# A change to a kernel

A Trainium2 kernel in raw Bass. Each change is traced through the code before it is run; then its result is given, and at the end why.

## The inputs

From the reference program:

~~~python
D_MODEL = 1024
BATCH = 1
SEQ = 512
DEPTH = 2
MLA_HEADS = 8
QK_NOPE_DIM = 64
QK_ROPE_DIM = 32
V_HEAD_DIM = 64
Q_LORA_RANK = 384
KV_LORA_RANK = 256
ROPE_THETA = 10000.0
Q_BLOCK = 128
MLA_WIDTH = MLA_HEADS * V_HEAD_DIM
POOL_WINDOWS = (2, 4, 8, 16)
POOL_GROUP_DIM = 64
POOL_WIDTH = len(POOL_WINDOWS) * POOL_GROUP_DIM
SG_HEADS = 4
SG_HEAD_DIM = 64
SG_WIDTH = SG_HEADS * SG_HEAD_DIM
SG_CHUNK = 128
D_MIX = MLA_WIDTH + POOL_WIDTH + SG_WIDTH
IN_COLS = Q_LORA_RANK + KV_LORA_RANK + QK_ROPE_DIM + POOL_WIDTH + 2 * SG_WIDTH
D_FF = -(-(8 * D_MODEL) // (3 * 256)) * 256
EPS = 1e-6
GRID_W = 64
CTX_LEN = 256
N_EVEN = (DEPTH + 1) // 2
N_ODD = DEPTH // 2
H_A = 4
DK_A = 128
DV_A = 128
H_B = 4
DK_B = 64
DV_B = 128
CONV_W = 3
CHUNK = 32
MIX_W = H_A * DV_A + H_B * DV_B
N_HEADS_C = 8
N_KV_C = 2
GROUP_C = N_HEADS_C // N_KV_C
HEAD_DIM = 128
AXIS_DIM = HEAD_DIM // 2
D_QKV_C = (N_HEADS_C + 2 * N_KV_C) * HEAD_DIM
D_FF_2 = ((8 * D_MODEL // 3 + 255) // 256) * 256
def setup_inputs(seed=0):
    out = dict(first_inputs(seed))
    for name, value in second_inputs(seed + 1).items():
        if name != "x":
            out[name + "_2"] = value
    return out
def setup_inputs(seed=0):
    import zlib
    import numpy as np
    out = dict(_drawn_inputs(seed))
    spreads = {}
    factors = {'q_norm': 8.0,
     'kv_norm': 6.834,
     'norm_g_2': 2.742,
     'hgrn_lb_2': 4.798,
     'ab_out_g_2': 8.0,
     'attn_qk_g_2': 8.0}
    for name, (base, spread) in spreads.items():
        noise = np.random.default_rng([zlib.crc32(name.encode()), seed]).standard_normal(out[name].shape)
        drawn = base * np.exp(spread * noise) if base else spread * noise
        out[name] = __import__('jax').numpy.asarray(drawn.astype(out[name].dtype))
    for name, factor in factors.items():
        out[name] = (out[name] * factor).astype(out[name].dtype)
    return out
~~~

## The kernel

This version passes the check below. Parts that the changes do not touch are left out, as marked.

~~~python
from contextlib import ExitStack, contextmanager
import numpy as np
import concourse.bass as bass
from concourse import mybir
F32 = mybir.dt.float32
F32R = mybir.dt.float32r
I32 = mybir.dt.int32
ALU = mybir.AluOpType
ACT = mybir.ActivationFunctionType
AX = mybir.AxisListType
P = 128
T = 512
TC = 256
D = 1024
KD = D // P
DEPTH = 2
EPS = 1e-6
QL, KVL, ROPE, POOLW, SGW = 384, 256, 32, 256, 256
# ... lines 19 to 29 left out
HA = 4
# ... lines 31 to 34 left out
    def did(self, engine, *names):
        self.n[engine] = self.n.get(engine, 0) + 1
        self.also(engine, *names)
        return 1
# ... lines 39 to 42 left out
    def at(self, engine, name, i=None):
        marks, bodies = self.known
        if not marks:
            return 1
        n, loop = marks[engine, name]
        if loop is None:
            return n
        body, times = bodies[engine, loop]
        return n + (times - 1 if i is None else i) * body
# ... lines 52 to 66 left out
    def turns(self, engine, handle, name, times, done=0):
# ... lines 68 to 75 left out
def tables():
    cols = {}
# ... lines 78 to 86 left out
    col = np.zeros((P, 4))
# ... lines 88 to 93 left out
    row, column = (t // 64).astype(np.float32), (t % 64).astype(np.float32)
# ... lines 95 to 107 left out
    same = s // CHUNK == q // CHUNK
# ... lines 109 to 117 left out
    gates = np.zeros((P, P))
# ... lines 119 to 123 left out
    at, parts = {}, []
    for name, a in cols.items():
        a = np.ascontiguousarray(a, np.float32)
        at[name] = (sum(x.shape[1] for x in parts), a.shape[1])
        parts.append(a)
    return np.concatenate(parts, axis=1), at
def build(nc, a, out, scratch, known):
    tally = Tally(known)
    did, at, now = tally.did, tally.at, tally.now
    ctx = ExitStack()
    with ctx:
# ... lines 135 to 146 left out
        def lay(start, *wanted):
            made = []
            for name, shape, dtype in wanted:
                made.append(place(name, shape, dtype, start))
                start += (size(shape) + 31) // 32 * 32
            return (*made, start)
# ... lines 153 to 157 left out
        sq = keep("sq", [P, 2, T])
        ht = keep("ht", [P, 2, T])
        rstd = keep("rstd", [P, T])
        ncol, eps = keep("ncol", [P, 40]), keep("eps", [P, 1])
        ident, ones = keep("ident", [P, P]), keep("ones", [P, P])
# ... lines 163 to 172 left out
        conv, g_ab, g_qk, gate_b = keep("conv", [P, 3, 4]), keep("g_ab", [P, KD]), keep("g_qk", [P, 2]), keep("gate_b", [16, 1])
        mlast = keep("mlast", [64, 1])
        dec = keep("dec", [P, 2, 4])
        arena = cursor[0]
        pool_inv, trig, stage = lay(arena, ("pool_inv", [P, 2, T], F32), ("trig", [P, T], F32))
        krope, end = lay(stage, ("krope", [P, T], F32))
        ug, vg, end = lay(end, ("ug", [P, 2, T], F32), ("vg", [P, 4, SGW], F32))
        latents = end
        cqH, cqL, ckH, ckL, end = lay(end, ("cqH", [P, 3, T], F32R), ("cqL", [P, 3, T], F32R),
                                      ("ckH", [P, 2, T], F32R), ("ckL", [P, 2, T], F32R))
        latq, latkv, vend = lay(end, ("latq", [P, 3, T], F32), ("latkv", [P, 2, T], F32))
        vtok, _ = lay(end, ("vtok", [P, 4, NH * VD], F32))
        pm, pt0, send = lay(vend, ("pm", [P, 4, T], F32), ("pt0", [P, 4, T], F32))
        pt1, _ = lay(latents, ("pt1", [P, 4, T], F32))
        pt = (pt0, pt1)
        prow, vstage = lay(vend, ("prow", [P, 2, T + 2 * PAD], F32))
        pw, pd, vr, _ = lay(vstage, ("pw", [P, 2, T + 2 * PAD], F32), ("pd", [P, 2, T], F32), ("vr", [P, 16], F32))
        vsq, _ = lay(vstage, ("vsq", [P, 4 * SGW], F32))
        qT, kend = lay(send, ("qT", [P, NH, T], F32))
        kT, end1 = lay(kend, ("kT", [P, NH, T], F32))
        posi, posf, posn, _ = lay(send, ("posi", [P, T], I32), ("posf", [P, T], F32), ("posn", [P, T], F32))
        smx, _ = lay(end1, ("smx", [P, 4, 4], F32))
        FH, FL, silu, _ = lay(stage, ("FH", [P, QUARTERS[0], T], F32R), ("FL", [P, QUARTERS[0], T], F32R), ("silu", [P, 2, T], F32))
        w_s, w_sT, b_s, w_p, sgrow, _ = lay(stage + 76 * 1024, ("w_s", [P, 4, P], F32), ("w_sT", [P, 4, P], F32), ("b_s", [1, 4 * P], F32),
                                            ("w_p", [P, 2, P], F32), ("sgrow", [P, SGW], F32))
        kc, vc, carryA, carryB, lasting = lay(arena, ("kc", [P, 2, TC], F32), ("vc", [P, 2, 2 * P], F32),
                                              ("carryA", [P, 2, HA, P], F32), ("carryB", [P, 2, 2, 2 * P], F32))
        run32, run128, see, hide, place_, gates, lasting2 = lay(
            lasting, ("run32", [P, T], F32), ("run128", [P, T], F32), ("see", [P, 2, P], F32), ("hide", [P, 2, P], F32),
            ("place", [P, 8, P], F32), ("gates", [P, P], F32))
        place_r, _ = lay(lasting2 - size([P, P]) - size([P, 8, P]), ("place_r", [P, 8, P], F32R))
        silu1, _ = lay(arena, ("silu1", [P, 2, T], F32))
        FH1, FL1, ctxend = lay(lasting2, ("FH1", [P, QUARTERS[0], T], F32R), ("FL1", [P, QUARTERS[0], T], F32R))
        cH, cL, ctxT1, _ = lay(lasting2, ("cH", [P, KD, TC], F32R), ("cL", [P, KD, TC], F32R), ("ctxT1", [P, KD, TC], F32))
        ctxin2, _ = lay(lasting2, ("ctxin2", [P, 2, D], F32))
        ctxin, _ = lay(stage + 76 * 1024, ("ctxin", [P, 2, D], F32))
# ... lines 209 to 211 left out
        class Latent:
            def __init__(self):
# ... lines 214 to 216 left out
                fr = lambda name, *shape: (f"t_{name}", [P, *shape], F32R)
                self.qa, self.ga, self.gb, s0, s1, self.va, self.vb, self.qb, self.kb, self.bg, last = lay(
                    lasting2, f("qa", HA, N), f("ga", HA, N), f("gb", HA, N), f("s0", HA, N), f("s1", HA, N), f("va", N // P, 4 * P),
                    f("vb", N // P, HA, P + 4), f("qb", 2, N), f("kb", 2, N), f("bg", N))
                self.s = (s0, s1)
                part = lasting2 + 3 * size([P, HA, N])
                whole = part + 2 * size([P, HA, N])
                self.braw, _ = lay(last, f("braw", HA, N + 2))
# ... lines 225 to 231 stand in the diff
                self.states, logs = [], inner
                for z in range(2):
                    states, logs = lay(logs, f(f"states{z}", TC // CHUNK + 1, P))
# ... lines 235 to 242 stand in the diff
                self.FH, self.FL, e = lay(lasting2, fr("FH", QUARTERS[0], N), fr("FL", QUARTERS[0], N))
                assert e <= part
                self.silu = ht
                self.y2, _ = lay(adaend, f("y2", KD, N))
        class Pass:
            def __init__(self, n, N, start):
                self.n, self.N = n, N
                f = lambda name, *shape: (f"{n}_{name}", [P, *shape], F32)
                fr = lambda name, *shape: (f"{n}_{name}", [P, *shape], F32R)
# ... lines 252 to 254 left out
        class ContextPass:
            def __init__(self):
# ... lines 257 to 259 left out
                fr = lambda name, *shape: (f"c_{name}", [P, *shape], F32R)
# ... lines 261 to 266 left out
                part = ctxend + 3 * size([P, HA, N])
# ... lines 268 to 279 left out
                self.cs, self.st = (cs0, cs1), (self.st0, self.st1)
                self.FH, self.FL, self.silu, e = lay(h_region, fr("FH", QUARTERS[0], N), fr("FL", QUARTERS[0], N), f("silu", 2, N))
                assert e <= h_region + 14 * 1024
                self.y2, _ = lay(PT_.last, f("y2", KD, N))
                self.nH, self.nL, _ = lay(lowest, fr("nH", KD, N), fr("nL", KD, N))
                self.kH, self.kL, e = lay(arena + size([P, 2, TC]) + size([P, 2, 2 * P]), fr("kH", KD, N), fr("kL", KD, N))
                assert e <= lasting2
# ... lines 287 to 292 stand in the diff
        j_y, _ = lay(j_end, ("j_y", [P, KD, T], F32))
        PM = Pass("m", T, lasting)
        xin, _ = lay(latents, ("xin", [P, 4, D], F32))
        xtok, _ = lay(lasting + 28 * 1024, ("xtok", [P, 4, D], F32))
        gdiag, _ = lay(arena, ("gdiag", [P, KD, P], F32))
        G = [ctx.enter_context(nc.psum_tensor(f"G{i}", [P, 512], F32)) for i in range(4)]
        S = [ctx.enter_context(nc.psum_tensor(f"S{i}", [P, 512], F32)) for i in range(2)]
        M = [ctx.enter_context(nc.psum_tensor(f"M{i}", [P, 512], F32)) for i in range(2)]
# ... lines 301 to 303 left out
        pe_done, act_done, dve_done = sem("pe_done"), sem("act_done"), sem("dve_done")
        raw_loaded = [[sem(f"raw_loaded{b}_{part}") for part in range(2)] for b in range(2)]
# ... lines 306 to 330 left out
        for name, n, cols in names:
# ... lines 332 to 368 left out
        UNITS = 4 * HA
# ... lines 370 to 377 left out
        def _(sp):
# ... lines 379 to 390 left out
            def modulation(c):
# ... lines 392 to 399 left out
                rows = a["ada_w_2"][l][KD // 2 * P * (h % 2):KD // 2 * P * (h % 2 + 1), block * 4 * P:block * 4 * P + 4 * P]
# ... lines 401 to 460 left out
            def first_block_weights(l):
# ... lines 462 to 468 left out
                rows = w.rearrange("(k p) m -> p k m", p=P)
# ... lines 470 to 586 left out
        def _(act):
            def here():
                return now("act")
# ... lines 590 to 608 left out
            def root(n, count, width, bank=M[0]):
                if n in ("t.n2", "m.n2", "m.n1"):
                    act.wait_ge(pe_done, at("pe", f"{n}.sq{KD - 1}"))
                    nc.scalar.activation(rstd[0:1, :], M[0][0:1, :], ACT.Copy).then_inc(act_done, did("act", f"{n}.row"))
                act.wait_ge(pe_done, at("pe", f"{n}.sum"))
                if root_before[0]:
                    act.wait_ge(pe_done, at("pe", root_before[0]))
                nc.scalar.activation(bank[:, 0:count], bank[:, 0:count], ACT.Sqrt, bias=eps[:, 0:1], scale=1.0 / width).then_inc(act_done, did("act", f"{n}.root"))
                root_before[0] = f"{n}.bc"
# ... lines 618 to 812 left out
            def context_recurrence():
                ps, N = PC, TC
                ig, lf, mm_, bl, ra, rb, wi, wk, em = (t[0:64, :] for t in ps.rows)
# ... lines 816 to 944 left out
            def latent_columns():
                ps, n = PT_, "t"
                c = first["t.ab"]
                def evict(dst, name, j, bank, func=ACT.Copy, **kw):
                    act.wait_ge(pe_done, at("pe", f"t.{name}{j}"))
                    nc.scalar.activation(dst[:, j, :], bank[:, :], func, **kw).then_inc(act_done, did("act", f"t.{name}{j}"))
# ... lines 951 to 983 left out
                act.wait_ge(pe_done, at("pe", "t.bg"))
                nc.scalar.activation(ps.bg[0:16, :], S[0][0:16, :], ACT.Identity, bias=gate_b[:, 0:1]).then_inc(act_done, did("act", "t.bg"))
                hi(c + 14)
                act.wait_ge(ctx_out, 16)
                for d in range(2):
                    for j in range(HA):
                        act.wait_ge(pe_done, at("pe", f"t.af{d}.{j}"))
# ... lines 991 to 996 stand in the diff
                    for j in range(count):
                        t, bank = first_tile[q] + j, G[(first_unit[q] + j) % 2]
# ... lines 999 to 1007 left out
                        next(between, None)
                for _ in between:
# ... lines 1010 to 1016 stand in the diff
                    else:
                        act.wait_ge(act_done, at("act", f"t.k1.{HA - 1}"))
                    for d in range(2):
                        nc.scalar.activation(ps.logs[:, h % 2, d, :], ps.s[d][:, h, :], ACT.Ln, bias=ones[:, 0:1], scale=lbn[:, d, h:h + 1])\
                            .then_inc(act_done, did("act", f"t.log{h}"))
                def decays(u):
                    e1, e2 = (ht[:, i, u % 2 * TC:u % 2 * TC + TC] for i in range(2))
                    act.wait_ge(dve_done, at("dve", f"t.A{u}.x"))
                    nc.scalar.activation(e2, e1, ACT.Exp, scale=-1.0).then_inc(act_done, did("act", f"t.A{u}.e2"))
                    nc.scalar.activation(ps.steps[:, u % 4, :], ps.steps[:, u % 4, :], ACT.Exp).then_inc(act_done, did("act", f"t.A{u}.step"))
                    act.wait_ge(act_done, at("act", f"t.A{u}.e2"))
                    nc.scalar.activation(e1, e1, ACT.Exp).then_inc(act_done, did("act", f"t.A{u}.e1"))
                def keys(u):
# ... lines 1030 to 1032 left out
                    nc.scalar.activation(rstd[:, 0:TC], G[2][:, 0:TC], ACT.Copy).then_inc(act_done, did("act", f"t.A{u}.kt"))
                logs(0)
                for s in range(-2, UNITS + 2):
                    if 0 <= s < UNITS:
                        keys(s)
                    if s % 4 == 1 and s // 4 + 1 < HA:
                        logs(s // 4 + 1)
                    if s + 2 < UNITS:
# ... lines 1041 to 1065 stand in the diff
                        h, d, p, half, _ = unit(u)
                        act.wait_ge(dve_done, at("dve", f"t.B{u}.x"))
                        if u == 0:
                            act.wait_ge(dve_done, at("dve", "t.colA"))
                        for q in range(2):
# ... lines 1071 to 1090 stand in the diff
                    nc.scalar.activation(hH[:, k, :], ht[:, k % 2, :], ACT.Copy).then_inc(act_done, did("act", f"t.m.H{k}"))
            def key_values():
# ... lines 1093 to 1104 left out
                for g in range(2):
                    act.wait_ge(pe_done, at("pe", "k.k1"))
                    nc.scalar.activation(kc[:, g, :], S[0][:, g * TC:g * TC + TC], ACT.Copy).then_inc(act_done, did("act", f"k.k{g}"))
                hi(c + 3)
                for k in range(TC // P):
                    act.wait_ge(pe_done, at("pe", "k.v1"))
                    nc.scalar.activation(vc[:, k, :], S[1][:, k * 2 * P:k * 2 * P + 2 * P], ACT.Copy).then_inc(act_done, did("act", f"k.v{k}"))
                yield
                act.wait_ge(act_done, at("act", "k.k1"))
                act.wait_ge(dve_done, at("dve", f"k.n1.L{KD - 1}"))
                nc.scalar.activation(sq[:, 0, :], kc[:, :, :].rearrange("p g t -> p (g t)"), ACT.Square).then_inc(act_done, did("act", "k.nk.sq"))
# ... lines 1116 to 1118 left out
            def projected(n, y, N, K, after=()):
                c = first[f"{n}.o"]
                for k in range(K):
                    act.wait_ge(pe_done, at("pe", f"{n}.o{k}"))
                    nc.scalar.activation(y[:, k, :], G[k % 4][:, 0:N], ACT.Copy).then_inc(act_done, did("act", f"{n}.y{k}"))
# ... lines 1124 to 1226 left out
        def _(dve):
            V = nc.vector
            def here():
                return now("dve")
# ... lines 1231 to 1530 left out
                def own(ins, name):
                    return ins.then_inc(dve_done, did("dve", f"c.{name}"))
# ... lines 1533 to 1570 left out
            def context_recurrence():
                ps, N, nsc, nch = PC, TC, PC.sc, PC.ch
                def own(ins, name):
                    return ins.then_inc(dve_done, did("dve", f"c.{name}"))
# ... lines 1575 to 1657 left out
                own(V.tensor_copy(ig, S[0][0:64, 0:N]), "ig")
                own(V.tensor_copy(lf, S[0][64:128, 0:N]), "fr")
# ... lines 1660 to 1664 left out
                own(V.tensor_scalar(em, em, 1.0, None, ALU.add), "onef")
                yield
                dve.wait_ge(act_done, at("act", "c.lnf"))
                own(V.scalar_tensor_tensor(lf, lf, 0.0, em, ALU.min, ALU.subtract), "lf")
# ... lines 1669 to 1675 left out
                own(V.tensor_tensor(ra, ig, bl, ALU.subtract), "ra")
                own(V.tensor_tensor(rb, bl, mrow, ALU.subtract), "rb")
                dve.wait_ge(dve_done, here())
                for d in range(2):
                    r = slice(32 * d, 32 * d + 32)
                    for t in range(nsc):
# ... lines 1682 to 1684 left out
                        end = q * P if d else q * P + P - 1
                        own(V.tensor_scalar(wi[r, cut], rb[r, cut], prev, None, ALU.add), f"wi{d}{t}")
                        own(V.tensor_scalar(wk[r, cut], ra[r, cut], rb[r, end:end + 1], None, ALU.add), "wk")
# ... lines 1688 to 1760 left out
                gates_of = lambda k: ps.ga[:, k, :] if k < HA else ps.gb[:, k - HA, :]
# ... lines 1762 to 1817 left out
            def second_half(ps, x, p, between=iter(())):
# ... lines 1819 to 1822 left out
                if n == "m":
                    added_sums("m.y2")
                    roots("m.y2")
                    for t in range(4):
                        for half in range(2):
# ... lines 1828 to 1830 left out
                            V.scalar_tensor_tensor(o, OUT[t][half][:, :], ncol[:, t:t + 1], o, ALU.mult, ALU.add).then_inc(dve_done, did("dve", f"out.{t}{half}"))
                else:
                    added(n, 2, ps.y2, x, gain(p, 3), N)
            def own(ins, name):
                return ins.then_inc(dve_done, did("dve", f"t.{name}"))
            def latent_columns():
# ... lines 1837 to 1870 left out
                tokens(ps.vb, "bv", 0)
                tokens(ps.vb, "bv", 1)
# ... lines 1873 to 1878 stand in the diff
                    for j in range(count):
                        t, bank = first_tile[q] + j, G[(first_unit[q] + j) % 2]
                        dve.wait_ge(act_done, at("act", f"c.silu{t}"))
                        dve.wait_ge(dve_done, here())
                        up, gate = bank[:, TC:2 * TC], ps.silu[:, t % 2, :]
                        V.tensor_tensor(ps.FH[:, j, :], gate, up, ALU.mult).then_inc(dve_done, did("dve", f"c.FH{t}"))
                        V.tensor_tensor(gate, gate, up, ALU.mult).then_inc(dve_done, did("dve", f"c.hf{t}"))
                        dve.wait_ge(dve_done, here())
                        V.tensor_tensor(ps.FL[:, j, :], gate, ps.FH[:, j, :].bitcast(F32), ALU.subtract).then_inc(dve_done, did("dve", f"c.FL{t}"))
# ... lines 1888 to 1901 left out
            def latent_recurrence():
# ... lines 1903 to 1910 left out
                def decays(u):
                    h, d, p, half, cut = unit(u)
                    b, e1, steps, mids = ps.logs[:, h % 2, d, cut], e1_of(u), ps.steps[:, u % 4, :], ps.mids[:, d, :]
                    way = slice(None, None, -1) if d else slice(None)
# ... lines 1915 to 1963 left out
                for s in range(-2, UNITS + 2):
# ... lines 1965 to 1968 left out
                    if 0 <= s < UNITS:
                        seen_a(s)
                    if s + 2 < UNITS:
                        decays(s + 2)
                    if 0 <= s + 1 < UNITS:
                        decayed(s + 1)
# ... lines 1975 to 2020 stand in the diff
                x_of = lambda u: ht[:, 0, u % 2 * TC:u % 2 * TC + TC]
                st_of = lambda u: ht[:, 1, u % 2 * TC:u % 2 * TC + TC]
                def weights_b(u):
                    h, d, p, half, cut = unit(u)
                    rows, x = places(h), x_of(u)
                    dve.wait_ge(pe_done, at("pe", f"t.B{u}.rows"))
# ... lines 2027 to 2040 left out
                def states_b(u):
                    h, d, p, half, _ = unit(u)
                    rows, cs, carry = places(h), ps.cs[u % 2], carryB[:, d, h // 2, 0:P + 1]
# ... lines 2044 to 2051 left out
                def sums_b(u):
                    h, d, p, half, _ = unit(u)
                    bank, dcol, ways = M[u % 2][:, :].rearrange("p (q c) -> p q c", q=2), ps.dcol[:, u % 2, :], ps.ways[:, h % 2, :, :]
# ... lines 2055 to 2062 left out
                    for q in range(2):
                        way = ways[:, 2 * half + q, :]
# ... lines 2065 to 2077 left out
                for s in range(UNITS + 3):
# ... lines 2079 to 2081 left out
                    if 0 <= s - 1 < UNITS:
                        states_b(s - 1)
                    if 0 <= s - 2 < UNITS:
                        sums_b(s - 2)
                    if s < UNITS:
# ... lines 2087 to 2103 stand in the diff
                for k in range(KD):
                    dve.wait_ge(pe_done, at("pe", f"t.hb{k}"))
                    if k >= 2:
                        dve.wait_ge(dve_done, at("dve", f"t.m.L{k - 2}"))
                    own(V.tensor_tensor(ht[:, k % 2, :], gates_of(k), (*G, *S, *M)[k][:, :], ALU.mult), f"h{k}")
# ... lines 2109 to 2111 left out
            def key_values():
# ... lines 2113 to 2124 left out
                dve.wait_ge(act_done, at("act", "k.nk.root"))
                dve.wait_ge(dve_done, here())
                V.reciprocal(ncol[:, 0:4], M[0][:, 0:4]).then_inc(dve_done, did("dve", "k.nk.rec"))
# ... lines 2128 to 2145 left out
            def crossed(i, b):
# ... lines 2147 to 2149 left out
                V.tensor_tensor(ht[:, b, :], G[2 + b][:, :], sin2[:, :], ALU.mult).then_inc(dve_done, did("dve", f"m.rs{g}"))
# ... lines 2151 to 2180 left out
            for s in range(4 * NH + 4):
# ... lines 2182 to 2187 left out
                if s < 4 * NH:
                    dve.wait_ge(pe_done, at("pe", f"m.scM{s}"))
                    dve.wait_ge(dve_done, here())
                    col = jcol[:, s % 4, :]
# ... lines 2192 to 2201 left out
                if 1 <= s <= 4 * NH:
                    q = s - 1
                    col = jcol[:, q % 4, :]
# ... lines 2205 to 2223 left out
        def _(pe):
# ... lines 2225 to 2272 left out
            def column_sums(n, K, cols, bank, col, mark):
                for k in range(K):
                    if k:
                        keep_busy(n, 1)
                    pe.wait_ge(act_done, at("act", mark(k)))
                    for t in range(cols // P):
                        last = mm(bank[:, col + t:col + t + 1], sq[:, k % 2 if K > 1 else col // (cols // P) % 2, t * P:t * P + P], ones[:, 0:1],
                                  start=(k == 0 and t == 0), stop=(k == K - 1 and t == cols // P - 1))
                    last.then_inc(pe_done, did("pe", mark(k)))
# ... lines 2282 to 2304 left out
            def feature_sums(n, K, cols=T):
                keep_busy(n, 8)
                if stats_before[0]:
                    pe.wait_ge(dve_done, at("dve", stats_before[0]))
                if n in ADDED:
                    added_columns(n, K, cols)
                elif n in ROWS:
                    for k in range(K):
                        row_sums(n, k)
                        if n != "m.n2":
                            keep_busy(n, 1)
                        elif k < KD - 1:
                            turned_residual(k)
                    row_columns(n)
                    if n == "m.n2":
                        turned_residual(KD - 1)
                else:
                    column_sums(n, K, cols, M[0], 0, lambda k: f"{n}.sq{k}")
                    tally.also("pe", f"{n}.sum")
                stats_before[0] = f"{n}.rec"
            def spread_roots(n, cols=T):
                keep_busy(n, 2)
                pe.wait_ge(dve_done, at("dve", f"{n}.rec"))
                to_all(M[1][:, 0:cols], 0).then_inc(pe_done, did("pe", f"{n}.bc"))
# ... lines 2329 to 2671 left out
            def context_recurrence():
# ... lines 2673 to 2731 left out
                ra, wk = (t[0:64, :] for t in (ps.rows[4], ps.rows[7]))
# ... lines 2733 to 2859 left out
            def latent_recurrence():
# ... lines 2861 to 2903 left out
                for s in range(-2, UNITS + 2):
                    if 0 <= s - 1 < UNITS:
                        pairs_a(s - 1)
                    if 0 <= s - 2 < UNITS:
                        out_a(s - 2)
                    if 0 <= s < UNITS:
# ... lines 2910 to 2930 stand in the diff
                def rows_b(u):
                    h, d, p, half, cut = unit(u)
                    rows, to_rows = places(h), place_r[:, 4 * d + h, :]
                    if u:
                        pe.wait_ge(dve_done, at("dve", f"t.B{u - 1}.st"))
                    else:
                        pe.wait_ge(dve_done, at("dve", "t.colE"))
# ... lines 2938 to 2942 left out
                    last.then_inc(pe_done, did("pe", f"t.B{u}.rows"))
                def pairs_b(u):
                    h, d, p, half, _ = unit(u)
                    rows = places(h)
                    pe.wait_ge(dve_done, at("dve", f"t.B{u}.kw"))
# ... lines 2948 to 2952 left out
                def out_b(u):
                    h, d, p, half, _ = unit(u)
                    rows, st, qw, cs = places(h), pieces(ht[:, 1, :], u), queries[u % 3], ps.cs[u % 2]
                    pe.wait_ge(dve_done, at("dve", f"t.B{u}.c"))
                    pe.wait_ge(dve_done, at("dve", f"t.B{u}.st"))
                    if u >= 2:
                        pe.wait_ge(dve_done, at("dve", f"t.B{u - 2}.way"))
# ... lines 2960 to 2965 left out
                def turned_b(u):
# ... lines 2967 to 2969 left out
                    pe.wait_ge(dve_done, at("dve", f"t.B{u}.way"))
# ... lines 2971 to 2973 left out
                    for q in range(2):
                        o = p * TC + q * P
# ... lines 2976 to 2981 stand in the diff
                        out_b(s - 2)
                    if 0 <= s - 3 < UNITS:
                        turned_b(s - 3)
# ... lines 2985 to 2994 stand in the diff
                for k, bank in enumerate((*G, *S, *M)):
                    to_all(bank[:, :], k * 4).then_inc(pe_done, did("pe", f"t.hb{k}"))
                tally.also("pe", "t.h.bc")
            def key_values():
# ... lines 2999 to 3019 left out
                pe.wait_ge(act_done, at("act", "k.nk.sq"))
# ... lines 3021 to 3026 left out
                pe.wait_ge(dve_done, at("dve", "k.nk.rec"))
# ... lines 3028 to 3061 left out
            def final_sums():
                pe.wait_ge(dve_done, at("dve", f"c.h{KD - 1}"))
                feature_sums("fin", KD)
# ... lines 3065 to 3071 stand in the diff
            second_half(PT_, key_values())
# ... lines 3073 to 3084 left out
            def head_roots(i):
                pe.wait_ge(dve_done, at("dve", f"m.p{i}.rec"))
# ... lines 3087 to 3214 left out
    table, at = tables()
# ... lines 3216 to 3225 left out
    _, known = program(({}, {}))
# ... lines 3227 to 3229 left out
~~~

## The check

Each version is built for the chip and then run in the instruction-level simulator with its race detector on. The run must end, and the outputs must be finite and agree with the reference within bounds. A version can fail by a data race, a semaphore race, a deadlock, NaN or inf, wrong values, a read of memory that it has not written, or a refusal by the build. The simulator fills memory that was never written with NaN and refuses most reads of bytes that still belong to an earlier tile. The race detector takes semaphore waits and drains, with what follows from them, as order. Queue order serves between TensorE's matmuls and transposes, except in the row-tile case below; on another engine it does not order a compute instruction's write after an earlier compute instruction's read, whatever the distance. It also counts as data races, when nothing orders them, two engines on one PSUM bank and 32-partition quadrant, reads included; two matmuls from different row tiles of one tiling mode into one bank and quadrant; and two Pool instructions in which different Q7 cores both read or both write the same 16 partitions, the cores being counted from each operand's start partition. A wait on an engine's compute instruction covers its earlier compute instructions. Most reads of SBUF or PSUM bytes last written under another tensor's name are refused, padding included.

## Change 1, to the kernel above

~~~diff
--- before.py
+++ after.py
@@ -225,7 +225,6 @@
                 self.ob, _ = lay(whole, f("ob", HA, N))
                 self.y, _ = lay(whole, f("y", KD, N))
                 self.last, self.part = last, part
-                *self.rows, _ = lay(part, *[f(x, N) for x in ("ig", "lf", "m", "bl", "ra", "rb", "wi", "wk")])
                 row = size([P, N])
                 self.both = [lay(part + k * row, fr(x, N))[0] for k, x in ((0, "rb_both"), (1, "wi_both"))]
                 inner = h_region + 14 * 1024
@@ -235,8 +234,8 @@
                     self.states.append(states)
                 self.logs, self.mids, self.steps, e = lay(logs, f("logs", 2, 2, N), f("mids", 2, N // CHUNK + 2), f("steps", 4, TC // CHUNK))
                 assert e <= h_region + 2 * size([P, KD, T]), (e, h_region)
-                self.em, self.colA, self.colW, self.colE, self.ktb, self.kw, cs0, cs1, self.dcol, self.ways, e = lay(
-                    inner, f("em", N), f("colA", N // P, 64), f("colW", N // P, 64), f("colE", N // P, 64), f("ktb", 2, N), f("kw", 2, 64),
+                self.colA, self.colW, self.colE, self.ktb, self.kw, cs0, cs1, self.dcol, self.ways, e = lay(
+                    inner, f("colA", N // P, 64), f("colW", N // P, 64), f("colE", N // P, 64), f("ktb", 2, N), f("kw", 2, 64),
                     f("cs0", 2, P + 4), f("cs1", 2, P + 4), f("dcol", 2, 2), f("both", 2, N // P, P))
                 assert e <= h_region + 2 * size([P, KD, T]), (e, h_region)
                 self.cs = (cs0, cs1)
@@ -287,6 +286,11 @@
         PT_ = Latent()
         PC = ContextPass()
         ctxT, _ = lay(PT_.part, ("ctxT", [P, KD, TC], F32))
+        ra_wk, rb_em, _ = lay(arena, ("ra_wk", [P, T], F32), ("rb_em", [P, T], F32))
+        held = {"ra": ra_wk[0:64, :], "wk": ra_wk[64:128, :], "rb": rb_em[0:64, :], "em": rb_em[64:128, :], "wi": PT_.bg[0:64, :],
+                "ig": ht[0:64, 0, :], "lf": ht[0:64, 1, :], "e": sq[0:64, 0, :], "bl": sq[0:64, 1, :], "m": rstd[0:64, :]}
+        HEAD_SLOTS = {0: 0, 1: 1, 2: 2, 3: 3, 7: 4, 11: 5, 15: 6}
+        HEAD_COLS = 160
         j_kl, j_vl, j_qc, j_pm, j_ptj, cos2, sin2, swap2, jcol, j_end = lay(
             lasting, ("kl", [P, 2, T], F32), ("vl", [P, 4, 2 * P], F32), ("qc", [P, NH, T], F32), ("pj", [P, 4, T + TC], F32),
             ("ptj", [P, 2, T + TC], F32), ("cos2", [P, T], F32), ("sin2", [P, T], F32), ("swap2", [P, P], F32), ("jcol", [P, 4, 8], F32))
@@ -991,6 +995,19 @@
                         nc.scalar.activation(ps.s[d][:, j, :], G[j][:, :], ACT.Sigmoid, scale=-1.0).then_inc(act_done, did("act", f"t.k{d}.{j}"))
                         if j % 2:
                             hi(c + 15 + 2 * d + j // 2)
+                        if d == 0 and j == 1:
+                            act.wait_ge(dve_done, at("dve", "t.fr"))
+                            nc.scalar.activation(held["e"], held["lf"], ACT.Abs).then_inc(act_done, did("act", "t.abs"))
+                            act.wait_ge(act_done, here())
+                            nc.scalar.activation(held["e"], held["e"], ACT.Exp, scale=-1.0).then_inc(act_done, did("act", "t.expf"))
+                        if d == 0 and j == 3:
+                            act.wait_ge(dve_done, at("dve", "t.onef"))
+                            nc.scalar.activation(held["e"], held["e"], ACT.Ln).then_inc(act_done, did("act", "t.lnf"))
+                        if d == 1 and j == 3:
+                            act.wait_ge(dve_done, at("dve", "t.wk"))
+                            nc.scalar.activation(held["wk"], held["wk"], ACT.Exp).then_inc(act_done, did("act", "t.wk"))
+                            nc.scalar.activation(held["em"], held["m"], ACT.Exp, scale=-1.0).then_inc(act_done, did("act", "t.em"))
+                            nc.scalar.activation(held["wi"], held["wi"], ACT.Exp).then_inc(act_done, did("act", "t.wi"))
             def context_feed_forward(between):
                 ps = PC
                 for q, count in enumerate(QUARTERS):
@@ -1010,7 +1027,6 @@
                     pass
             def latent_recurrence():
                 ps = PT_
-                lf, mrow, wi, wk, em = (t[0:64, :] for t in (ps.rows[1], ps.rows[2], ps.rows[6], ps.rows[7], ps.em))
                 def logs(h):
                     if h >= 2:
                         act.wait_ge(dve_done, at("dve", f"t.A{4 * h - 5}.x"))
@@ -1041,25 +1057,12 @@
                         decays(s + 2)
                     if s < UNITS + 1:
                         yield
-                for k, bank in enumerate((S[1], M[0])):
+                for k, bank in enumerate((M[0], M[1])):
                     act.wait_ge(pe_done, at("pe", f"t.ktb{k}"))
                     nc.scalar.activation(ps.ktb[:, k, :], bank[:, :], ACT.Copy).then_inc(act_done, did("act", f"t.ktb{k}"))
-                act.wait_ge(dve_done, at("dve", "t.fr"))
-                nc.scalar.activation(em, lf, ACT.Abs).then_inc(act_done, did("act", "t.abs"))
-                act.wait_ge(act_done, here())
-                nc.scalar.activation(em, em, ACT.Exp, scale=-1.0).then_inc(act_done, did("act", "t.expf"))
-                yield
-                act.wait_ge(dve_done, at("dve", "t.onef"))
-                nc.scalar.activation(em, em, ACT.Ln).then_inc(act_done, did("act", "t.lnf"))
-                yield
-                act.wait_ge(dve_done, at("dve", "t.wk"))
-                nc.scalar.activation(wk, wk, ACT.Exp).then_inc(act_done, did("act", "t.wk"))
-                nc.scalar.activation(em, mrow, ACT.Exp, scale=-1.0).then_inc(act_done, did("act", "t.em"))
-                nc.scalar.activation(wi, wi, ACT.Exp).then_inc(act_done, did("act", "t.wi"))
-                act.wait_ge(act_done, here())
-                for name, dst, src in zip(("rb", "wi"), ps.both, (ps.rows[5][0:64, :], wi)):
-                    nc.scalar.activation(dst[0:64, :], src, ACT.Copy).then_inc(act_done, did("act", f"t.{name}.H"))
-                yield
+                act.wait_ge(pe_done, at("pe", f"t.A{UNITS - 1}.o"))
+                for name, dst in zip(("rb", "wi"), ps.both):
+                    nc.scalar.activation(dst[0:64, :], held[name], ACT.Copy).then_inc(act_done, did("act", f"t.{name}.H"))
                 yield
                 for u in range(UNITS + 3):
                     if u < UNITS:
@@ -1071,20 +1074,22 @@
                             t = ht[:, 0, u % 2 * TC + q * P:u % 2 * TC + q * P + P]
                             nc.scalar.activation(t, t, ACT.Exp, bias=ps.colA[:, 2 * half + q, 32 * d + h:32 * d + h + 1])\
                                 .then_inc(act_done, did("act", f"t.B{u}.e{q}"))
+                    if u in HEAD_SLOTS:
+                        head_square(HEAD_SLOTS[u])
                     yield
+            def head_square(k):
+                act.wait_ge(dve_done, at("dve", f"t.B{4 * (k - HA) + 3}.o" if k >= HA else f"t.A{UNITS - 1}.o"))
+                if k:
+                    act.wait_ge(pe_done, at("pe", f"t.hs{k - 1}"))
+                o = PT_.qa[:, k, :] if k < HA else PT_.ob[:, k - HA, :]
+                nc.scalar.activation(rstd[:, :], o, ACT.Square).then_inc(act_done, did("act", f"t.hs{k}"))
             def latent_heads():
                 ps, N, nsc = PT_, T, PT_.sc
-                for k in range(KD):
-                    o = ps.qa[:, k, :] if k < HA else ps.ob[:, k - HA, :]
-                    if k >= 2:
-                        act.wait_ge(pe_done, at("pe", f"t.hs{k - 2}"))
-                    else:
-                        act.wait_ge(dve_done, at("dve", f"t.B{UNITS - 1}.o"))
-                    nc.scalar.activation(sq[:, k % 2, :], o, ACT.Square).then_inc(act_done, did("act", f"t.hs{k}"))
+                head_square(KD - 1)
                 act.wait_ge(pe_done, at("pe", f"c.up{FT - 1}"))
                 act.dma_start(xT[:, :, :].rearrange("p k t -> p (k t)"), scratch[0]).then_inc(x_back, 16)
                 act.dma_start(ctxT[:, :, :].rearrange("p k t -> p (k t)"), scratch[1]).then_inc(ctx_back, 16)
-                root("t.h", KD * nsc, P, G[0])
+                root("t.h", KD * nsc, P, S[0][:, HEAD_COLS:HEAD_COLS + KD * nsc])
                 stats_before[0] = "t.h.sum"
                 for k in range(KD):
                     act.wait_ge(dve_done, at("dve", f"t.h{k}"))
@@ -1873,6 +1878,40 @@
                 for j in range(2):
                     dve.wait_ge(act_done, at("act", f"t.bqk{j}"))
                     own(V.tensor_scalar(ps.qb[:, j, :], ps.qb[:, j, :], DKB ** -0.5, None, ALU.mult), f"qs{j}")
+                gate_rows()
+            def gate_rows():
+                N, nsc = T, PT_.sc
+                ig, lf, e, mrow, bl, ra, rb, wi, wk = (held[x] for x in ("ig", "lf", "e", "m", "bl", "ra", "rb", "wi", "wk"))
+                dve.wait_ge(pe_done, at("pe", "t.gates"))
+                dve.wait_ge(dve_done, here())
+                own(V.tensor_copy(ig, S[0][0:64, :]), "ig")
+                own(V.tensor_copy(lf, S[0][64:128, :]), "fr")
+                dve.wait_ge(act_done, at("act", "t.expf"))
+                own(V.tensor_scalar(e, e, 1.0, None, ALU.add), "onef")
+                dve.wait_ge(act_done, at("act", "t.lnf"))
+                own(V.scalar_tensor_tensor(lf, lf, 0.0, e, ALU.min, ALU.subtract), "lf")
+                dve.wait_ge(dve_done, here())
+                for d in range(2):
+                    r = slice(32 * d, 32 * d + 32)
+                    way = slice(None, None, -1) if d else slice(None)
+                    own(V.tensor_tensor_scan(out=mrow[r, way], data0=lf[r, way], data1=ig[r, way], initial=mlast[r, 0:1], op0=ALU.add, op1=ALU.max), f"m{d}")
+                    own(V.tensor_tensor_scan(out=bl[r, way], data0=run128[r, 0:N], data1=lf[r, way], initial=0.0, op0=ALU.mult, op1=ALU.add), f"bl{d}")
+                dve.wait_ge(dve_done, here())
+                own(V.tensor_tensor(ra, ig, bl, ALU.subtract), "ra")
+                own(V.tensor_tensor(rb, bl, mrow, ALU.subtract), "rb")
+                dve.wait_ge(dve_done, here())
+                for d in range(2):
+                    r = slice(32 * d, 32 * d + 32)
+                    for t in range(nsc):
+                        q = nsc - 1 - t if d else t
+                        cut = slice(q * P, q * P + P)
+                        if t:
+                            prev = mrow[r, (q + 1) * P:(q + 1) * P + 1] if d else mrow[r, q * P - 1:q * P]
+                        else:
+                            prev = mlast[r, 0:1]
+                        end = q * P if d else q * P + P - 1
+                        own(V.tensor_scalar(wi[r, cut], rb[r, cut], prev, None, ALU.add), f"wi{d}{t}")
+                        own(V.tensor_scalar(wk[r, cut], ra[r, cut], rb[r, end:end + 1], None, ALU.add), "wk")
             def context_feed_forward(between):
                 ps, total = PC, PC.y2
                 for q, count in enumerate(QUARTERS):
@@ -1975,46 +2014,11 @@
                     if s < UNITS + 1:
                         yield
                 N, nsc = T, PT_.sc
-                ig, lf, mrow, bl, ra, rb, wi, wk = (t[0:64, :] for t in ps.rows)
-                em = ps.em[0:64, :]
-                dve.wait_ge(pe_done, at("pe", "t.gates"))
-                dve.wait_ge(dve_done, here())
-                own(V.tensor_copy(ig, S[0][0:64, :]), "ig")
-                own(V.tensor_copy(lf, S[0][64:128, :]), "fr")
-                yield
-                dve.wait_ge(act_done, at("act", "t.expf"))
-                own(V.tensor_scalar(em, em, 1.0, None, ALU.add), "onef")
-                dve.wait_ge(act_done, at("act", "t.lnf"))
-                own(V.scalar_tensor_tensor(lf, lf, 0.0, em, ALU.min, ALU.subtract), "lf")
-                dve.wait_ge(dve_done, here())
-                for d in range(2):
-                    r = slice(32 * d, 32 * d + 32)
-                    way = slice(None, None, -1) if d else slice(None)
-                    own(V.tensor_tensor_scan(out=mrow[r, way], data0=lf[r, way], data1=ig[r, way], initial=mlast[r, 0:1], op0=ALU.add, op1=ALU.max), f"m{d}")
-                    own(V.tensor_tensor_scan(out=bl[r, way], data0=run128[r, 0:N], data1=lf[r, way], initial=0.0, op0=ALU.mult, op1=ALU.add), f"bl{d}")
-                yield
-                dve.wait_ge(dve_done, here())
-                own(V.tensor_tensor(ra, ig, bl, ALU.subtract), "ra")
-                own(V.tensor_tensor(rb, bl, mrow, ALU.subtract), "rb")
-                dve.wait_ge(dve_done, here())
-                for d in range(2):
-                    r = slice(32 * d, 32 * d + 32)
-                    for t in range(nsc):
-                        q = nsc - 1 - t if d else t
-                        cut = slice(q * P, q * P + P)
-                        if t:
-                            prev = mrow[r, (q + 1) * P:(q + 1) * P + 1] if d else mrow[r, q * P - 1:q * P]
-                        else:
-                            prev = mlast[r, 0:1]
-                        end = q * P if d else q * P + P - 1
-                        own(V.tensor_scalar(wi[r, cut], rb[r, cut], prev, None, ALU.add), f"wi{d}{t}")
-                        own(V.tensor_scalar(wk[r, cut], ra[r, cut], rb[r, end:end + 1], None, ALU.add), "wk")
-                yield
-                for name, dst, src in zip(("rb", "wi"), ps.both, (rb, wi)):
+                for name, dst in zip(("rb", "wi"), ps.both):
                     dve.wait_ge(act_done, at("act", f"t.{name}.H"))
-                    own(V.tensor_tensor(dst[64:128, :], src, dst[0:64, :].bitcast(F32), ALU.subtract), f"{name}.L")
+                    own(V.tensor_tensor(dst[64:128, :], held[name], dst[0:64, :].bitcast(F32), ALU.subtract), f"{name}.L")
                 dve.wait_ge(pe_done, at("pe", "t.cols"))
-                for name, dst, src in (("colA", ps.colA, S[0][:, 0:TC]), ("colW", ps.colW, S[0][:, TC:2 * TC]), ("colE", ps.colE, S[1][:, 0:TC])):
+                for name, dst, src in (("colA", ps.colA, S[1][:, 0:TC]), ("colW", ps.colW, S[0][:, TC:2 * TC]), ("colE", ps.colE, S[0][:, 0:TC])):
                     own(V.tensor_copy(dst[:, :, :].rearrange("p q c -> p (q c)"), src), name)
                 places = lambda h: slice(64 * (h % 2), 64 * (h % 2) + 64)
                 queries = (sq[:, 0, 0:TC], sq[:, 0, TC:2 * TC], sq[:, 1, 0:TC])
@@ -2087,17 +2091,21 @@
                         kept_b(s)
                     if 0 <= s - 3 < UNITS:
                         out_b(s - 3)
+                    if s in HEAD_SLOTS:
+                        head_gate(HEAD_SLOTS[s])
                     yield
+            def head_gate(k):
+                gate = PT_.ga[:, k, :] if k < HA else PT_.gb[:, k - HA, :]
+                o = PT_.qa[:, k, :] if k < HA else PT_.ob[:, k - HA, :]
+                dve.wait_ge(dve_done, here())
+                own(V.scalar_tensor_tensor(gate, o, g_ab[:, k:k + 1], gate, ALU.mult, ALU.mult), f"hg{k}")
             def latent_heads():
                 ps, N, nsc = PT_, T, PT_.sc
                 gates_of = lambda k: ps.ga[:, k, :] if k < HA else ps.gb[:, k - HA, :]
-                dve.wait_ge(dve_done, here())
-                for k in range(KD):
-                    o = ps.qa[:, k, :] if k < HA else ps.ob[:, k - HA, :]
-                    own(V.scalar_tensor_tensor(gates_of(k), o, g_ab[:, k:k + 1], gates_of(k), ALU.mult, ALU.mult), f"hg{k}")
+                head_gate(KD - 1)
                 dve.wait_ge(act_done, at("act", "t.h.root"))
                 dve.wait_ge(dve_done, here())
-                own(V.reciprocal(ncol[:, 0:KD * nsc], G[0][:, 0:KD * nsc]), "h.rec")
+                own(V.reciprocal(ncol[:, 0:KD * nsc], S[0][:, HEAD_COLS:HEAD_COLS + KD * nsc]), "h.rec")
                 def rest(k):
                     dve.wait_ge(act_done, at("act", f"t.m.H{k}"))
                     own(V.tensor_tensor(hL[:, k, :], ht[:, k % 2, :], hH[:, k, :].bitcast(F32), ALU.subtract), f"m.L{k}")
@@ -2910,21 +2918,15 @@
                         inside_a(s)
                     if s < UNITS + 1:
                         yield
-                pe.wait_ge(act_done, at("act", "t.bg"))
-                mm(S[0][:, :], gates[0:16, :], ps.bg[0:16, :], start=True, stop=True).then_inc(pe_done, did("pe", "t.gates"))
-                for k, bank in enumerate((S[1], M[0])):
+                pe.wait_ge(dve_done, at("dve", f"t.A{UNITS - 1}.s"))
+                for bank, col, name, r in ((S[1], 0, "ra", 0), (S[0], TC, "wk", 64), (S[0], 0, "em", 64)):
+                    for q in range(4):
+                        last = nc.tensor.transpose(bank[:, col + q * 64:col + q * 64 + 64], held[name][:, q * P:q * P + P], ident[r:r + 64, r:r + 64])
+                last.then_inc(pe_done, did("pe", "t.cols"))
+                for k, bank in enumerate((M[0], M[1])):
                     for q in range(4):
                         last = nc.tensor.transpose(bank[:, q * P:q * P + P], ps.kb[:, k, q * P:q * P + P], ident[:, :])
                     last.then_inc(pe_done, did("pe", f"t.ktb{k}"))
-                yield
-                yield
-                yield
-                ra, wk, em = (t[0:64, :] for t in (ps.rows[4], ps.rows[7], ps.em))
-                pe.wait_ge(act_done, at("act", "t.em"))
-                for bank, col, src in ((S[0], 0, ra), (S[0], TC, wk), (S[1], 0, em)):
-                    for q in range(4):
-                        last = nc.tensor.transpose(bank[:, col + q * 64:col + q * 64 + 64], src[:, q * P:q * P + P], ident[0:64, 0:64])
-                last.then_inc(pe_done, did("pe", "t.cols"))
                 yield
                 queries = (sq[:, 0, 0:TC], sq[:, 0, TC:2 * TC], sq[:, 1, 0:TC])
                 places = lambda h: slice(64 * (h % 2), 64 * (h % 2) + 64)
@@ -2976,6 +2978,8 @@
                         last = nc.tensor.transpose(S[1][:, o:o + P], ps.ways[:, h % 2, 2 * half + q, :], ident[:, :])
                     last.then_inc(pe_done, did("pe", f"t.B{u}.turned"))
                 for s in range(UNITS + 3):
+                    if s - 1 in HEAD_SLOTS:
+                        head_sum(HEAD_SLOTS[s - 1], f"t.B{s - 2}.c" if s >= 2 else None)
                     if 0 <= s - 1 < UNITS:
                         pairs_b(s - 1)
                     if 0 <= s - 2 < UNITS:
@@ -2985,10 +2989,20 @@
                     if s < UNITS:
                         rows_b(s)
                     yield
+            def head_sum(k, read):
+                if read:
+                    pe.wait_ge(dve_done, at("dve", read))
+                pe.wait_ge(act_done, at("act", f"t.hs{k}"))
+                for t in range(4):
+                    o = HEAD_COLS + 4 * k + t
+                    last = mm(S[0][:, o:o + 1], rstd[:, t * P:t * P + P], ones[:, 0:1], start=True, stop=True)
+                last.then_inc(pe_done, did("pe", f"t.hs{k}"))
+            def gate_product():
+                pe.wait_ge(act_done, at("act", "t.bg"))
+                mm(S[0][:, :], gates[0:16, :], PT_.bg[0:16, :], start=True, stop=True).then_inc(pe_done, did("pe", "t.gates"))
             def latent_heads():
                 pe.wait_ge(dve_done, at("dve", f"t.B{UNITS - 1}.o"))
-                for k in range(KD):
-                    column_sums("t.h", 1, T, G[0], k * 4, lambda _: f"t.hs{k}")
+                head_sum(KD - 1, f"t.B{UNITS - 1}.c")
                 tally.also("pe", "t.h.sum")
                 stats_before[0] = "t.h.rec"
                 pe.wait_ge(dve_done, at("dve", "t.h.rec"))
@@ -3065,7 +3079,7 @@
             project_out("c", TC, ((3, final_sums), (5, lambda: spread_roots("fin")), (7, context_again)))
             stats("t.n1", KD)
             columns(PT_, hH, hL, "t.n1", (), ((2, lambda: feature_sums("c.y1", KD, TC)), (3, lambda: spread_roots("c.y1", TC)),
-                                              (5, lambda: feature_sums("c.n2", KD, TC)), (6, lambda: spread_roots("c.n2", TC))))
+                                              (5, lambda: feature_sums("c.n2", KD, TC)), (6, lambda: spread_roots("c.n2", TC)), (13, gate_product)))
             context_feed_forward(latent_recurrence())
             latent_heads()
             project_out("t", T, ((2, lambda: feature_sums("c.y2", KD, TC)), (4, lambda: spread_roots("c.y2", TC))))
~~~

### Trace

1. Diff in order.
- `Latent`: `self.rows` and `self.em` go; `colA` to `ways` slide down 2 KiB from `inner`.
- New `ra_wk`, `rb_em` at `arena`; `held` views into them, `PT_.bg`, `ht`, `sq`, `rstd`; `HEAD_SLOTS`, `HEAD_COLS`.
- ACT `latent_columns`: abs/exp/ln and the exps of wk, m, wi move here.
- ACT recurrence: `ktb` from M[0], M[1]; `both` from `held`; `head_square` into `rstd`; `root` on S[0] columns 160 to 191.
- DVE: `gate_rows` ends `latent_columns`; colA from S[1], colE from S[0]; `head_gate`.
- PE: gate product at hook 13; three groups of transposes; `head_sum` into S[0]; the shorter tail after the A units.

2. Space. `ra_wk` is 512*4 = 2048 bytes and `rb_em` 2048, so arena bytes 0 to 4095. `kc` is 2*256*4 = 2048 and `vc` 2*256*4 = 2048, the same 4096, so `carryA` at 4096 is untouched. `kc` and `vc` are filled in `key_values` (`k.k`, `k.v`), which `second_half(PT_, key_values())` reaches after `latent_heads()`, before their printed readers. No stale name there.

3. Does the gate product deadlock? PE waits `t.bg`; ACT evicts bg before any af tile. ACT then waits `t.fr` only after the d=0, j=1 eviction and its `hi(...)`. If hook 13 falls after one or two af groups, those fill G[0] to G[3], which need only earlier evictions, so PE reaches the product. The numbering inside `columns` is left out. On DVE, `gate_rows` comes last, after `qs1`; the omitted lines 1837 to 1870 show no printed wait on an ACT mark after `t.expf`. No cycle is visible.

4. Gate-row handshakes. DVE copies ig and fr; ACT waits `t.fr`, makes abs, waits `here()`, makes expf; DVE waits `t.expf`, adds one; ACT waits `t.onef`, takes Ln; DVE waits `t.lnf`. Then scans, `here()`, ra and rb, `here()`, wi and wk over t = 0..3, d = 0, 1. The last mark is `t.wk`, for which ACT waits before the three exps. m rows are read by DVE (wi) before `t.wk` and by ACT afterwards. Each transfer has its wait.

5. Who used those bytes before? `PT_.bg` is read by the gate matmul; DVE writes wi only after `t.gates`. Earlier ACT users of `ht`, `sq`, `rstd` precede `t.bg` in ACT's order, PE's reads precede `t.gates`, and DVE waits `here()`. Waits cover earlier instructions, so the first writes are ordered, as long as the omitted c.n2 work precedes these points.

6. Who overwrites them? `rstd` is next written by ACT `t.A{u}.kt`, after ACT's own read in `t.em`. Queue order does not order that pair. The kt tile comes from PE's G[2], behind decay results: `decays` waits `t.A{u}.x`, and its ACT instructions follow `t.em`; anything waiting for `t.A{u}.e1` covers `t.em`. The PE wait in between is left out, but data flow requires that link. `ht` is rewritten by DVE after ig was read by ra, closed by the `here()` after ra; ACT's reading of lf is covered by `t.expf`.

7. Operand legality. `lf` and `e` start at partition 0; the scans use equal r; wk has ra and its scalar rb in one quadrant and an output 64 higher. The exp into `held["em"]` shifts partitions on its output only. Transposes of wk and em start at row 64 and use `ident[64:128, 64:128]`, itself an identity.

8. Row tiles. ra (row tile 0) goes to S[1]; wk and em (both row tile 64) go to S[0] columns 256 and 0. The Trainium skill's PSUM page has two row tiles in one bank and quadrant collide; here each bank sees one row tile. DVE reads colA from S[1], colW at TC, colE at 0: they match.

9. Is wk finished before the transposes? PE waits only `t.A15.s`. A-unit DVE work follows ACT's `decays`, which follow `t.em` and `t.wi`, so the wait carries them.

10. M[1] for `ktb` is new; before it was S[1] and M[0]. If `out_a(15)` leaves its result in M[1] and DVE's `t.A15.o` reads it, `t.A15.s` might not cover that read. The bank of `out_a` and the meaning of `.s` are left out. This stays the most serious open place. The next use is ordered: ACT reads M[1], then makes `t.rb.H`, DVE waits for that, and `out_b` waits for DVE `.c`.

11. `both` overlays the s0 region. ACT waits `t.A15.o` on PE, behind all earlier PE readers and what they waited for. `ktb`, at 3 to 7 KiB from `inner`, lies on the states; PE read them in `out_a`, before the ktb transposes, and ACT waits for those.

12. Yields. After the A units, formerly DVE, PE and ACT each had four before B s=0; now each has one. The three stay in step, so the interleave with the feed-forward tiles is the same in kind.

13. Head loop. u=0: ACT squares k=0 after `t.A15.o`. PE s=1: `head_sum(0, None)` writes S[0] columns 160 to 163, inside colE's bank; `rows_b(0)` already waited for `t.colE`. s=2: waits `t.B0.c`; `pairs_b(0)` was issued at s=1, so no cycle. s=8: k=4 waits `t.B6.c`; ACT's square at u=7 waits `t.B3.o`, made by DVE at s=6. s=16: k=6, `t.B14.c`, and `t.B11.o` for the square. End: k=7 waits `t.B15.c` and `t.B15.o`. Each `head_square(k)` after the first waits `t.hs{k-1}`, so the single `rstd` buffer is safe between them.

14. Does `start=True` in `head_sum` spoil other columns of S[0]? The PSUM page says the flag clears bits, not data, and the previous group was read under `.c`. Equally a later pairs group leaves columns 160 to 191 alone if it ends below them; `cs0` and `cs1` are laid as 2 by 132 columns, which fits the choice of 160, though the pairs lines are left out.

15. `head_gate(4)` at s=7 follows DVE B3.o and waits `here()`; ACT only reads o. `root` gets a 32-column slice, 8*4, after `t.h.sum`; DVE takes the reciprocal after the root, and PE rewrites S[0] in `t.hb` after `t.h.rec`.

16. Weighing. No printed line gives a failure. A PSUM race on M[1] ranks first among the possible faults, then an order problem in the omitted columns code. The riskiest printed access is `head_sum` into S[0], closed by `pe.wait_ge(dve_done, at("dve", read))` and, for the first, by the wait on `t.colE`. The forecast is a pass.

Verdict before the run: it passes the check (chance of passing: 66 in 100).

### Result

The version passed the check. It also gave the right result on a Trainium2 chip.

## Why change 1 passed

A near version failed with a data race:

~~~text
PsumBankConflict: PSUM bank conflict (core 0): PE WRITE(S0) and the earlier PE WRITE(S0) both use PSUM bank 4, partitions 0-31, and nothing orders them: the earlier instruction is PE instruction #8852 and engine PE is only synchronized with PE instructions through #8802. PSUM collision: two Tensor Engine matmuls from different row tiles (stationary operands at SBUF partitions 0 and 64, tiling mode 64x128) write the same PSUM bank quadrant (partitions 0-127 and 0-127) without ordering. The PE array runs different row tiles of one tiling mode concurrently; on trn2 this is NRT error 1004 (PSUM_COLLISION) at 4 or more fp32 columns per matmul and silently wrong sums at 1-2 columns.
[cut]
~~~

From that version to this one:

~~~diff
--- before.py
+++ after.py
@@ -2019,5 +2019,5 @@
                     own(V.tensor_tensor(dst[64:128, :], held[name], dst[0:64, :].bitcast(F32), ALU.subtract), f"{name}.L")
                 dve.wait_ge(pe_done, at("pe", "t.cols"))
-                for name, dst, src in (("colA", ps.colA, S[0][:, 0:TC]), ("colW", ps.colW, S[0][:, TC:2 * TC]), ("colE", ps.colE, S[1][:, 0:TC])):
+                for name, dst, src in (("colA", ps.colA, S[1][:, 0:TC]), ("colW", ps.colW, S[0][:, TC:2 * TC]), ("colE", ps.colE, S[0][:, 0:TC])):
                     own(V.tensor_copy(dst[:, :, :].rearrange("p q c -> p (q c)"), src), name)
                 places = lambda h: slice(64 * (h % 2), 64 * (h % 2) + 64)
@@ -2920,5 +2920,5 @@
                         yield
                 pe.wait_ge(dve_done, at("dve", f"t.A{UNITS - 1}.s"))
-                for bank, col, name, r in ((S[0], 0, "ra", 0), (S[0], TC, "wk", 64), (S[1], 0, "em", 64)):
+                for bank, col, name, r in ((S[1], 0, "ra", 0), (S[0], TC, "wk", 64), (S[0], 0, "em", 64)):
                     for q in range(4):
                         last = nc.tensor.transpose(bank[:, col + q * 64:col + q * 64 + 64], held[name][:, q * P:q * P + P], ident[r:r + 64, r:r + 64])
~~~

The place most easily broken is the set of three transposes. `held` puts `ra` on partitions 0 to 63 and `wk` and `em` on 64 to 127, so the transposes come from row tiles 0 and 64. In the removed lines all three sources were `[0:64, :]` with `ident[0:64, 0:64]`, one row tile, so `ra` and `wk` could share S[0].

The line that keeps it right is `for bank, col, name, r in ((S[1], 0, "ra", 0), (S[0], TC, "wk", 64), (S[0], 0, "em", 64))`. S[1] receives only row tile 0 and S[0] only row tile 64. DVE follows with `colA` from S[1] and `colE` from S[0].

The near version kept `ra` in S[0] beside `wk`. Its message reports two PE writes to S0, stationary operands at SBUF partitions 0 and 64, tiling mode 64x128, unordered; the pair is likely an `ra` and a `wk` transpose. The deciding rule is in the message, the check's text and the Trainium skill's PSUM page: different row tiles of one tiling mode run concurrently and must not write one bank and quadrant without ordering, for which queue order does not serve. Both message and page give error 1004. The near version on a chip: not run; the version here gave the right result on the chip.

The trace in hindsight. Step 8 decided it: it places row tile 0 in S[1] and row tile 64 in S[0], "each bank sees one row tile", which is exactly what the near version lacked. Step 16 instead ranks `head_sum` as the riskiest printed access and M[1] as the first possible fault; neither appears in the near run. Steps 3, 5, 6, 10 and 14 leaned on left-out lines: the numbering inside `columns`, the c.n2 work, the PE wait before `kt`, the bank of `out_a`, and the extent of the pairs columns. The result settles for this schedule that step 10's M[1] conflict, step 3's deadlock and step 14's overlap did not occur.

To carry over. When operands are packed into different partition halves, recheck every transpose or matmul that reads them: the start partition now picks the row tile, and two row tiles of one tiling mode that write the same quadrant need separate PSUM banks or an ordering other than the TensorE queue.
